# The tensor engine's modulation sub-block product (`ada_sub`): operands, passes and PSUM rows used

A Trainium2 kernel in raw Bass, reviewed for correctness before it was run.

## The reference

~~~python
import jax, jax.numpy as jnp
from jax import lax
import numpy as np
D_MODEL = 2048
BATCH = 1
SEQ = 256
DEPTH = 2
DEC_BATCH = 8
DEC_SEQ = 16
PAST_LEN = 512
CHUNK = 64
N_MIXERS = 2
N_SB_LAYERS = (DEPTH + 1) // 2
N_POOL_LAYERS = DEPTH // 2
N_HEADS = 16
HEAD_DIM = D_MODEL // N_HEADS
Q_BLOCK = 128
POOL_WINDOWS = (2, 4, 8, 16)
N_POOL_GROUPS = len(POOL_WINDOWS)
POOL_GROUP = D_MODEL // N_POOL_GROUPS
POOL_STATE = max(POOL_WINDOWS) - 1
D_FF = -(-8 * D_MODEL // (3 * 256)) * 256
N_MOD = 6
EPS = 1e-6
kernel_name = 'stickbreak_pool_streaming_encoder_step'
def rms_norm(x, g):
    xf = x.astype(jnp.float32)
    y = xf * lax.rsqrt(jnp.mean(xf * xf, axis=-1, keepdims=True) + EPS)
    return (y * g.astype(jnp.float32)).astype(x.dtype)
def ada_modulation(c, w, b):
    mod = jax.nn.silu(c) @ w + b
    return [m[:, None, :] for m in jnp.split(mod, N_MOD, axis=-1)]
def qkv_project(h, w_qkv, g_q, g_k):
    b, t, _ = h.shape
    qkv = (h @ w_qkv).reshape(b, t, 3, N_HEADS, HEAD_DIM)
    q = rms_norm(qkv[:, :, 0], g_q)
    k = rms_norm(qkv[:, :, 1], g_k)
    return q, k, qkv[:, :, 2]
def stick_breaking(q, k, v, q_pos, k_pos):
    z = jnp.einsum('bqhd,bkhd->bhqk', q, k, preferred_element_type=jnp.float32) * (HEAD_DIM ** -0.5)
    causal = k_pos[None, :] < q_pos[:, None]
    ls_neg = jax.nn.log_sigmoid(-z)
    log_1m = jnp.where(causal, ls_neg, 0.0)
    later = lax.cumsum(log_1m, axis=3, reverse=True) - log_1m
    weights = jnp.where(causal, jnp.exp(z + ls_neg + later), 0.0)
    return jnp.einsum('bhqk,bkhd->bqhd', weights.astype(v.dtype), v)
def sb_prompt(q, k, v):
    t = q.shape[1]
    outs = []
    for start in range(0, t, Q_BLOCK):
        end = min(start + Q_BLOCK, t)
        outs.append(stick_breaking(q[:, start:end], k[:, :end], v[:, :end],
                                   jnp.arange(start, end), jnp.arange(end)))
    return jnp.concatenate(outs, axis=1)
def sb_sample(q, k, v, k_past, v_past):
    p, t = k_past.shape[1], q.shape[1]
    k_all = jnp.concatenate([k_past, k], axis=1)
    v_all = jnp.concatenate([v_past, v], axis=1)
    return stick_breaking(q, k_all, v_all, p + jnp.arange(t), jnp.arange(p + t))
def pool_mixer(u, history, n_hist, w_pool, pool_scale):
    t = u.shape[1]
    seq = jnp.concatenate([history, u], axis=1)
    csum = jnp.cumsum(seq.astype(jnp.float32), axis=1)
    csum = jnp.pad(csum, ((0, 0), (1, 0), (0, 0)))
    csum_end = csum[:, POOL_STATE + 1:POOL_STATE + 1 + t]
    pos = jnp.arange(t)
    outs = []
    for g, w in enumerate(POOL_WINDOWS):
        sl = slice(g * POOL_GROUP, (g + 1) * POOL_GROUP)
        csum_start = csum[:, POOL_STATE + 1 - w:POOL_STATE + 1 - w + t, sl]
        count = jnp.minimum(n_hist + pos + 1, w).astype(jnp.float32)[None, :, None]
        mean = (csum_end[..., sl] - csum_start) / count
        diff = (mean - u[..., sl].astype(jnp.float32)).astype(u.dtype)
        outs.append(diff @ w_pool[g])
    out = jnp.concatenate(outs, axis=-1) * pool_scale
    return out, seq[:, -POOL_STATE:]
def swiglu(h, w_gate, w_up, w_down):
    return (jax.nn.silu(h @ w_gate) * (h @ w_up)) @ w_down
def trunk(x, c, k_cache, v_cache, pool_cache, w_ada, b_ada, g_mix, g_ffn, w_qkv, g_q, g_k, w_o,
          w_pool, pool_scale, w_gate, w_up, w_down):
    b, t, _ = x.shape
    is_sample = k_cache is not None
    n_hist = k_cache.shape[2] if is_sample else 0
    new_k, new_v, new_pool = [], [], []
    for i in range(DEPTH):
        shift1, scale1, gate1, shift2, scale2, gate2 = ada_modulation(c, w_ada[i], b_ada[i])
        h = rms_norm(x, g_mix[i]) * (1.0 + scale1) + shift1
        j = i // N_MIXERS
        if i % N_MIXERS == 0:
            q, k, v = qkv_project(h, w_qkv[j], g_q[j], g_k[j])
            o = sb_sample(q, k, v, k_cache[j], v_cache[j]) if is_sample else sb_prompt(q, k, v)
            mix = o.reshape(b, t, D_MODEL) @ w_o[j]
            new_k.append(k)
            new_v.append(v)
        else:
            hist = pool_cache[j] if is_sample else jnp.zeros((b, POOL_STATE, D_MODEL), h.dtype)
            mix, st = pool_mixer(h, hist, n_hist, w_pool[j], pool_scale[j])
            new_pool.append(st)
        x = x + gate1 * mix
        h = rms_norm(x, g_ffn[i]) * (1.0 + scale2) + shift2
        x = x + gate2 * swiglu(h, w_gate[i], w_up[i], w_down[i])
    return x, jnp.stack(new_k), jnp.stack(new_v), jnp.stack(new_pool)
def setup_inputs(seed: int = 0) -> dict:
    key = jax.random.key(seed)
    ks = jax.random.split(key, 24)
    f32 = jnp.float32
    nrm = lambda k, shape, s: jax.random.normal(k, shape, f32) * s
    return {
        'x_prompt': nrm(ks[0], (BATCH, SEQ, D_MODEL), 1.0),
        'x_sample': nrm(ks[1], (DEC_BATCH, DEC_SEQ, D_MODEL), 1.0),
        'c_prompt': nrm(ks[2], (BATCH, D_MODEL), 1.0),
        'c_sample': nrm(ks[3], (DEC_BATCH, D_MODEL), 1.0),
        'cache_k': nrm(ks[4], (N_SB_LAYERS, DEC_BATCH, PAST_LEN, N_HEADS, HEAD_DIM), 1.0),
        'cache_v': nrm(ks[5], (N_SB_LAYERS, DEC_BATCH, PAST_LEN, N_HEADS, HEAD_DIM), 1.0),
        'state_pool': nrm(ks[6], (N_POOL_LAYERS, DEC_BATCH, POOL_STATE, D_MODEL), 1.0),
        'w_ada': nrm(ks[7], (DEPTH, D_MODEL, N_MOD * D_MODEL), 0.5 * D_MODEL ** -0.5),
        'b_ada': nrm(ks[8], (DEPTH, N_MOD * D_MODEL), 0.01),
        'g_mix': 1.0 + nrm(ks[9], (DEPTH, D_MODEL), 0.01),
        'g_ffn': 1.0 + nrm(ks[10], (DEPTH, D_MODEL), 0.01),
        'w_qkv': nrm(ks[11], (N_SB_LAYERS, D_MODEL, 3 * D_MODEL), D_MODEL ** -0.5),
        'g_q': 1.0 + nrm(ks[12], (N_SB_LAYERS, HEAD_DIM), 0.01),
        'g_k': 1.0 + nrm(ks[13], (N_SB_LAYERS, HEAD_DIM), 0.01),
        'w_o': nrm(ks[14], (N_SB_LAYERS, D_MODEL, D_MODEL), D_MODEL ** -0.5),
        'w_pool': nrm(ks[15], (N_POOL_LAYERS, N_POOL_GROUPS, POOL_GROUP, POOL_GROUP), POOL_GROUP ** -0.5),
        'pool_scale': 1.0 + nrm(ks[16], (N_POOL_LAYERS, D_MODEL), 0.1),
        'w_gate': nrm(ks[17], (DEPTH, D_MODEL, D_FF), D_MODEL ** -0.5),
        'w_up': nrm(ks[18], (DEPTH, D_MODEL, D_FF), D_MODEL ** -0.5),
        'w_down': nrm(ks[19], (DEPTH, D_FF, D_MODEL), D_FF ** -0.5),
    }
def reference(x_prompt, x_sample, c_prompt, c_sample, cache_k, cache_v, state_pool,
              w_ada, b_ada, g_mix, g_ffn, w_qkv, g_q, g_k, w_o, w_pool, pool_scale,
              w_gate, w_up, w_down):
    y_prompt, k_prompt, v_prompt, pool_prompt = trunk(
        x_prompt, c_prompt, None, None, None, w_ada, b_ada, g_mix, g_ffn, w_qkv, g_q, g_k, w_o,
        w_pool, pool_scale, w_gate, w_up, w_down)
    y_sample, k_sample, v_sample, pool_sample = trunk(
        x_sample, c_sample, cache_k, cache_v, state_pool, w_ada, b_ada, g_mix, g_ffn, w_qkv, g_q, g_k,
        w_o, w_pool, pool_scale, w_gate, w_up, w_down)
    return (y_prompt, y_sample, k_prompt, v_prompt, pool_prompt, k_sample, v_sample, pool_sample)
_drawn_inputs = setup_inputs
def setup_inputs(seed=0):
    import zlib
    import numpy as np
    out = dict(_drawn_inputs(seed))
    spreads = {}
    factors = {'b_ada': 3.338, 'g_mix': 5.613, 'g_ffn': 8.0, 'g_q': 8.0, 'g_k': 5.506}
    for name, (base, spread) in spreads.items():
        noise = np.random.default_rng([zlib.crc32(name.encode()), seed]).standard_normal(out[name].shape)
        drawn = base * np.exp(spread * noise) if base else spread * noise
        out[name] = __import__('jax').numpy.asarray(drawn.astype(out[name].dtype))
    for name, factor in factors.items():
        out[name] = (out[name] * factor).astype(out[name].dtype)
    return out
~~~

## The kernel before

This version passed the check below.

Parts that the change does not touch are left out, as marked.

~~~python
from contextlib import ExitStack, contextmanager
import numpy as np
import concourse.bass as bass
from concourse import mybir
f32 = mybir.dt.float32
f32r = mybir.dt.float32r
bf16 = mybir.dt.bfloat16
ACT = mybir.ActivationFunctionType
ALU = mybir.AluOpType
AX = mybir.AxisListType
ds = bass.ds
P = 128
D = 2048
KT = D // P
NH, HD = 16, 128
PROMPT, STREAMS, STEP = 256, 8, 16
SAMPLE = STREAMS * STEP
TOK = PROMPT + SAMPLE
TT = TOK // P
PAST = 512
PKT = PAST // P
FF = 5632
CHUNKS = FF // 512
NC = 1 + STREAMS
NMOD = 6
MODT = NMOD * D // P
STATE = 15
WINDOWS = (2, 4, 8, 16)
EPS = 1e-6
SCALE = HD ** -0.5
HG = 4
HQ = 4 * STEP
WIN = P + STEP
W_ADA = 0
W_QKV = 8
W_O = W_QKV + 6 * HG
W_FFN0 = W_O + 8
W_POOL = W_FFN0 + 5 * CHUNKS
W_FFN1 = W_POOL + 1
W_REST1 = W_FFN1 + 5
W_END = W_REST1 + 3 * (CHUNKS - 1)
ADA_QKV, ADA_O, ADA_FFN = 8, 8 + 3 * HG, 8 + 3 * HG + 4
ADA_LAST = ADA_FFN + 2 * CHUNKS
R_O, R_FFN0, R_POOL = 0, 4, 4 + 4 * CHUNKS
R_FFN1 = R_POOL + 4
R_END = R_FFN1 + 4 * CHUNKS
SHIFT1, SCALE1, GATE1, SHIFT2, SCALE2, GATE2 = (i * KT for i in range(NMOD))
EXT = STATE + PROMPT + STREAMS * (STATE + STEP)
C18 = 2 * NC
C32 = 32
class Tally:
    def __init__(self, sem):
# ... lines 53 to 70 left out
def encoder_step(nc, x_prompt, x_sample, c_prompt, c_sample, cache_k, cache_v, state_pool,
# ... lines 72 to 76 left out
    with ctx:
        sem_of = {}
        def sem(name):
            sem_of[name] = ctx.enter_context(nc.semaphore(name))
            return sem_of[name]
        q_scratch = nc.dram_tensor("q_scratch", (TOK, D), f32).ap()
# ... lines 83 to 86 left out
        def nxt(name, shape, dt=f32):
# ... lines 88 to 90 left out
            return at(o, name, shape, dt), o
        x, _ = nxt("x", [P, KT, TOK])
        h_hi, H0 = nxt("h_hi", [P, KT, TOK], f32r)
        h_lo, _ = nxt("h_lo", [P, KT, TOK], f32r)
        raw, RAW = nxt("raw", [P, 4, 4, 512])
        w_hi, R1 = nxt("w_hi", [P, 4, 4, 512], f32r)
        w_lo, _ = nxt("w_lo", [P, 4, 4, 512], f32r)
        act_f, R2 = nxt("act_f", [P, 4, TOK])
        act_hi, _ = nxt("act_hi", [P, 4, TOK], f32r)
        act_lo, _ = nxt("act_lo", [P, 4, TOK], f32r)
        modT, _ = nxt("modT", [P, 2, MODT, NC])
        par, _ = nxt("par", [P, 2 * MODT + 5 * KT])
        coef, _ = nxt("coef", [P, KT, NC])
        c18, _ = nxt("c18", [P, KT * C18 + 48], f32r)
        c32, _ = nxt("c32", [P, KT, C32], bf16)
        ident, _ = nxt("ident", [P, P])
        ones, _ = nxt("ones", [P, P])
        tri, _ = nxt("tri", [P, P])
        mask, _ = nxt("mask", [P, 512])
        fold, _ = nxt("fold", [C18, NC])
        mod18, MOD = nxt("mod18", [C18, 512])
        fold32, _ = nxt("fold32", [P, NC])
        gqk, _ = nxt("gqk", [P, 2, HD])
        rsb, _ = nxt("rsb", [P, TOK])
# ... lines 115 to 118 left out
        mod128 = at(MOD, "mod128", [P, 512])
        w_top = at(R1, "w_top", [P, 4, 2, 4, 512], bf16)
        w_mid = at(R1 + 32768, "w_mid", [P, 4, 4, 512])
        c_rest = at(H0 + 42496, "c_rest", [P, 2, KT, NC])
        xrow = at(H0, "xrow", [P, TT, D])
        crow = at(H0 + 24576, "crow", [NC, D])
        csil = at(H0 + 32768, "csil", [NC, D])
        prow = at(H0 + 40960, "prow", [96, 3, P])
        yrow = at(H0, "yrow", [P, TT, D])
# ... lines 128 to 153 left out
        bank = ctx.enter_context(nc.psum_tensor("bank", [P, 8, 512], f32))
# ... lines 155 to 197 left out
        def per_stream(m, n=4):
            return m[:, :, 1:NC].unsqueeze(3).to_broadcast([P, n, STREAMS, STEP])
        def ext_views(t, n=2):
            s = t[:, 0:n, STATE + PROMPT:EXT].rearrange("p k (b t) -> p k b t", b=STREAMS)
            return t[:, 0:n, STATE:STATE + PROMPT], s[:, :, :, STATE:STATE + STEP], s[:, :, :, 0:STATE]
        def half(t, q):
            return t[:, 4 * q:4 * q + 4].rearrange("p (i b) k n -> p i (b k n)", i=2)
        def mid_top(s):
            return w_mid[:, s].bitcast(bf16).rearrange("p k (n two) -> p k n two", two=2)[:, :, :, 1]
        parG = par[:, 2 * MODT:]
        c_hi = c18[:, 0:KT * C18].rearrange("p (k c) -> p k c", c=C18)
        hist_rows = state_pool[0].rearrange("b t n -> (b t) n")
        def norm_plan(n):
            layer, ffn = n // 2, n % 2
            return (SCALE2 if ffn else SCALE1), (SHIFT2 if ffn else SHIFT1), KT * (2 * ffn + layer), layer
        def unit(W, n):
            return W + n // 4, n % 4
# ... lines 215 to 222 left out
        XR, HR = (0, 4, 8, 16), (0, 4, 8, 8)
        STAT_BANK = (5, 2, 4, 4)
        block = ctx.enter_context(nc.Block())
        @block.sync
        def _(sp):
            def load(W, s, src, first=False):
                if not first:
                    sp.wait_ge(lo_ready, 4 * W + s - 3)
                sp.dma_start(raw[:, s], src).then_inc(raw_loaded[s], 16)
            def load_ada(W, layer, j, first=False):
                for s in range(4):
# ... lines 234 to 247 left out
            def load_cache(col, j, ahead=0):
                src = (cache_k if j < 8 else cache_v)[0, j % 8].rearrange("(k p) h d -> p k (h d)", p=P)
                sp.dma_start(raw[:, j % 4], src[:, :, ahead:][:, :, ds(col, 512)]).then_inc(kv_loaded[j % 4], 16)
            def load_tok(col, ahead=0):
                cols = ds(col, 512)
# ... lines 253 to 282 left out
            for s in range(4):
                sp.wait_ge(kv_used, 16 * HG - 3 + s)
                src = ada_src(0, ADA_O, s // 2) if s % 2 else o_rows(0, s // 2)
                sp.dma_start(raw[:, s], src).then_inc(raw_loaded[s], 16)
            for i in range(4):
                for j in range(4):
# ... lines 289 to 293 left out
            def load_mixed(W, layer, c, a):
                for i, w in enumerate((w_gate, w_up)):
                    for j in range(4):
                        load_pair(W + 2 * i, j, rows(w[layer, j * 512:(j + 1) * 512, ds(c * 512, 512)]), 1, a + i)
# ... lines 298 to 316 left out
            with sp.Fori(0, CHUNKS - 1) as c:
                W = W_REST1 + c * 3
# ... lines 319 to 330 left out
        def _(pool):
# ... lines 332 to 350 left out
            do(pool.memset(fold[:], 0.0))
            for off in (0, NC):
                do(pool.affine_select(out=fold[:], in_=fold[:], compare_op=ALU.not_equal, fill=1.0, base=-off,
                                      pattern=[[-1, NC]], channel_multiplier=1))
            do(pool.memset(fold32[:], 0.0))
            for j in range(4):
                for r in range(3):
                    do(pool.affine_select(out=fold32[:], in_=fold32[:], compare_op=ALU.not_equal, fill=1.0,
                                          base=-(C32 * j + NC * r), pattern=[[-1, NC]], channel_multiplier=1))
            for i in range(4):
                do(pool.iota(icount[:, i, :], pattern=[[1, 16]], base=1, channel_multiplier=0,
# ... lines 362 to 388 left out
        def _(act):
            step = Tally(act_step)
            def hi(W, subs, first=False):
                for s in subs:
                    act.wait_ge(raw_loaded[s], 16 * W + 16)
                    if not first:
                        act.wait_ge(sub_used, 4 * W + s - 3)
                    act.activation(w_hi[:, s], raw[:, s], ACT.Copy).then_inc(hi_ready, 1)
            def top(W, subs):
                for s in subs:
                    act.wait_ge(raw_loaded[s], 16 * W + 16)
                    act.wait_ge(sub_used, 4 * W + s - 3)
                    act.activation(w_top[:, s, 0], raw[:, s], ACT.Copy).then_inc(hi_ready, 1)
            def mixed(W, n):
                W, s = unit(W, n)
# ... lines 404 to 407 left out
            def dense(W, n):
                W, s = unit(W, n)
                hi(W, [s])
            def mod_out(used, a, acc_bank, first=False, three=True):
                act.wait_ge(sub_used, used)
                if not first:
                    act.wait_ge(ada_t, a)
                if three:
                    act.activation(mod128[:], bank[:, acc_bank, :], ACT.Copy).then_inc(mod_ready, 1)
                else:
                    act.activation(mod18[:], bank[0:C18, acc_bank, :], ACT.Copy).then_inc(mod_ready, 1)
            def norm_stats(n):
                for g in range(4):
# ... lines 421 to 446 left out
            act.dma_start(crow[0:1], c_prompt).then_inc(c_loaded, 16)
            act.dma_start(crow[1:NC], c_sample).then_inc(c_loaded, 16)
            for t in range(TT):
                src = x_prompt[0, t * P:(t + 1) * P] if t < 2 else x_sample.rearrange("b t n -> (b t) n")
                act.dma_start(xrow[:, t], src).then_inc(x_loaded, 16)
            for i in range(2):
                act.dma_start(prow[:, i], b_ada[i].rearrange("(a n) -> a n", n=P)).then_inc(par_loaded, 16)
            for i, g in enumerate((g_mix, g_ffn)):
                for l in range(2):
                    r = KT * (2 * i + l)
                    act.dma_start(prow[r:r + KT, 2], g[l].rearrange("(a n) -> a n", n=P)).then_inc(par_loaded, 16)
            act.dma_start(prow[4 * KT:5 * KT, 2], pool_scale[0].rearrange("(a n) -> a n", n=P)).then_inc(par_loaded, 16)
            for i, g in enumerate((g_q, g_k)):
                act.dma_start(gqk[:, i], g[0:1, :].to_broadcast([P, HD])).then_inc(gqk_loaded, 16)
            act.wait_ge(c_loaded, 32)
# ... lines 462 to 504 left out
            def qkv_block(n, last):
                g, i = n // 3, n % 3
                W = W_QKV + 2 * n
# ... lines 508 to 533 left out
            with loop(act, 0, HG, {step: 8}) as g:
# ... lines 535 to 542 left out
                def values_hi(b):
                    j = 8 + b
                    act.wait_ge(kv_loaded[j % 4], 64 * g + 16 * (j // 4) + 16)
                    for i in range(2):
                        if i == 0 and b >= 2:
                            act.wait_ge(half_used, 8 * g + b - 1)
                        else:
                            act.wait_ge(kv_used, 16 * g + j - 1)
                        act.activation(s_hi[:, j % 2, 2 * i:2 * i + 2, :], raw[:, j % 4, 2 * i:2 * i + 2, :], ACT.Copy).then_inc(cache_hi, 1)
                def query_hi(b):
                    if b >= 2:
# ... lines 554 to 621 left out
            for i in range(4):
                W = W_O + 2 * i
# ... lines 624 to 707 left out
        def _(dve):
# ... lines 709 to 711 left out
            def lo(W, subs):
                for s in subs:
                    dve.wait_ge(hi_ready, 4 * W + s + 1)
                    dve.tensor_tensor(w_lo[:, s], raw[:, s], w_hi[:, s].bitcast(f32), ALU.subtract).then_inc(lo_ready, 1)
            def mid(W, s):
                dve.wait_ge(hi_ready, 4 * W + s + 1)
                dve.tensor_tensor(w_mid[:, s], raw[:, s], w_top[:, s, 0], ALU.subtract).then_inc(lo_ready, 1)
                dve.wait_ge(lo_ready, 4 * W + s + 1)
                dve.tensor_tensor(w_top[:, s, 1], w_mid[:, s], mid_top(s), ALU.subtract).then_inc(top_rest, 1)
            def mixed(W, n):
                W, s = unit(W, n)
# ... lines 723 to 729 left out
            def mod_in(a, layer, j, t_bank):
                dve.wait_ge(ada_t, a + 1)
                bias = par[:, ds(MODT * layer + 4 * j, 4)].unsqueeze(2).to_broadcast([P, 4, NC])
                dve.tensor_tensor(modT[:, layer, ds(4 * j, 4), :],
                                  bank[:, t_bank, 0:4 * NC].rearrange("p (k c) -> p k c", k=4),
                                  bias, ALU.add).then_inc(ada_done, 1)
            def norm_coef(n):
                scale, _, gain, layer = norm_plan(n)
                dve.wait_ge(ada_done, (8, 20, 46, 46)[n])
                step.mark(dve.scalar_tensor_tensor(coef[:], modT[:, layer, scale:scale + KT, :], 1.0,
                                                   parG[:, gain:gain + KT].unsqueeze(2).to_broadcast([P, KT, NC]),
                                                   ALU.add, ALU.mult))
            def norm_root(n):
# ... lines 743 to 785 left out
            ADD = 5
            def c_pieces():
                c_all, left = c_rest[:, 0], c_rest[:, 1]
                dve.memset(c32[:], 0.0).then_inc(c32_ready, 1)
                dve.wait_ge(c32_ready, 1)
                dve.tensor_copy(c32[:, :, 0:NC], c_all).then_inc(c32_ready, 1)
                dve.wait_ge(c32_ready, 2)
                dve.tensor_tensor(left, c_all, c32[:, :, 0:NC], ALU.subtract).then_inc(c32_ready, 1)
                dve.wait_ge(c32_ready, 3)
                dve.tensor_copy(c32[:, :, NC:2 * NC], left).then_inc(c32_ready, 1)
                dve.wait_ge(c32_ready, 4)
                dve.tensor_tensor(c32[:, :, 2 * NC:3 * NC], left, c32[:, :, NC:2 * NC], ALU.subtract).then_inc(c32_ready, 1)
            dve.memset(c18[:, KT * C18:].bitcast(f32), 0.0).then_inc(c18_ready, 1)
            dve.wait_ge(const_ready, 1)
            for i, w in enumerate(WINDOWS):
                step.mark(dve.tensor_scalar(icount[:, i], icount[:, i], float(w), None, ALU.min))
            own()
            step.mark(dve.reciprocal(icount[:], icount[:]))
            dve.wait_ge(cT_done, 1)
            cT = bank[:, 6, 0:KT * NC].rearrange("p (k c) -> p k c", c=NC)
            dve.tensor_copy(c_hi[:, :, 0:NC], cT).then_inc(c18_ready, 1)
            dve.wait_ge(c18_ready, 2)
            dve.tensor_tensor(c_hi[:, :, NC:C18], cT, c_hi[:, :, 0:NC].bitcast(f32), ALU.subtract).then_inc(c18_ready, 1)
            dve.tensor_copy(c_rest[:, 0], cT).then_inc(c18_ready, 1)
            lo(0, range(4))
            dve.wait_ge(parT_done, 1)
            dve.tensor_copy(par[:], bank[:, 7, 0:2 * MODT + 5 * KT]).then_inc(par_ready, 1)
            lo(1, range(3))
            for i in range(0, 12, 2):
# ... lines 815 to 859 left out
            def qkv_block(n, last):
                W = W_QKV + 2 * n
# ... lines 862 to 886 left out
            with loop(dve, 0, HG, {step: 8}) as g:
# ... lines 888 to 892 left out
                def cache_rest(j):
                    for i in range(2):
# ... lines 895 to 898 left out
                        else:
                            src = raw[:, j % 4, 2 * i:2 * i + 2, :]
                        dve.tensor_tensor(s_lo[:, j % 4, 2 * i:2 * i + 2, :], src, s_hi[:, j % 2, 2 * i:2 * i + 2, :].bitcast(f32),
                                          ALU.subtract).then_inc(cache_lo, 1)
# ... lines 903 to 977 left out
                for b in range(5, STREAMS):
                    cache_rest(8 + b); out_past(b - 2)
                out_past(6)
                out_past(7)
                dve.wait_ge(opast_taken, 8 * g + 8)
                dve.wait_ge(oself_taken, 2 * g + 2)
                dve.tensor_tensor(o_f[:], o_f[:], o_new[:], ALU.add).then_inc(group_done, 1)
                dve.wait_ge(ofhi_ready, g + 1)
                k = ds(g * 4, 4)
                dve.tensor_tensor(h_lo[:, k, PROMPT:TOK], o_f[:], h_hi[:, k, PROMPT:TOK].bitcast(f32), ALU.subtract).then_inc(o_split, 1)
            own()
            for n in range(4):
                mixed(W_O, n)
            for i in range(4):
                W = W_O + 2 * i
                mixed(W, 4)
                if i:
                    mod_in(ADA_O + i - 1, 0, ADA_O + i - 1, other_half(i))
                for n in range(5, 10):
                    mixed(W, n)
                if i < 3:
                    mixed(W, 10)
                dve.wait_ge(sub_used, 4 * W + 7)
                if i:
                    dve.wait_ge(residual_taken, i)
                add_quad(4 * (i % 2), 4 * i, 0, GATE1)
                if i < 3:
                    mixed(W, 11)
            mod_in(ADA_O + 3, 0, ADA_O + 3, other_half(3))
            norm_coef(1)
            norm_root(1)
            norm_apply(1, W_FFN0, BETWEEN_1)
            def times_up(c, used):
                dve.wait_ge(gate_taken, c + 1)
                for m in range(4):
                    if m < 3:
                        dve.wait_ge(up_tile, 3 * c + m + 1)
                    else:
                        dve.wait_ge(sub_used, used)
                    dve.tensor_tensor(act_f[:, m], act_f[:, m], bank[:, m, 0:TOK], ALU.mult).then_inc(act_f_ready, 1)
            def down_add(used, s, r, layer):
                dve.wait_ge(sub_used, used)
                dve.wait_ge(residual_taken, r + s)
                add_quad(down_bank(s), 4 * s, layer, GATE2)
            def mixed_chunk(W, c, a, layer, r, following):
                for n in range(4, 12):
                    mixed(W, n)
                mod_in(a, 1, a - 24, 4)
                for n in range(12, 16):
                    mixed(W, n)
                dense(W, 16); dense(W, 17)
                times_up(c, 4 * W + 15)
                dense(W, 18)
                mod_in(a + 1, 1, a - 23, 3)
                dense(W, 19)
                dve.wait_ge(ada_done, a + 2)
                for s in range(4):
                    down_add(4 * W + 17 + s, s, r, layer)
                    following(W, 20 + s)
            def dense_chunk(W, c, r, last=False):
                for n in range(4, 11):
                    dense(W, n)
                times_up(c, 4 * W + 8)
                dense(W, 11)
                for s in range(4):
                    if not last:
                        dense(W, 12 + s)
                    down_add(4 * W + 9 + s, s, r, 1)
            with loop(dve, 0, CHUNKS - 1, {step: 4 * ADD}) as c:
                mixed_chunk(W_FFN0 + c * 5, c, ADA_FFN + c * 2, 0, R_FFN0 + c * 4, mixed)
            mixed_chunk(W_FFN0 + 5 * (CHUNKS - 1), CHUNKS - 1, ADA_FFN + 2 * (CHUNKS - 1), 0, R_FFN0 + 4 * (CHUNKS - 1), dense)
            norm_coef(2)
            norm_root(2)
            gate = modT[:, 1, GATE1:GATE1 + KT, :]
            step.mark(dve.tensor_tensor(gate, gate, parG[:, 4 * KT:5 * KT].unsqueeze(2).to_broadcast([P, KT, NC]), ALU.mult))
            def pooled(s):
                dve.wait_ge(sub_used, 4 * W_POOL + s + 1)
                dve.wait_ge(residual_taken, R_POOL + s)
                add_quad(4, 4 * s, 1, GATE1)
            u_p, u_s, _ = ext_views(ext)
            def mixer_input(j):
                own()
                if j:
                    dve.wait_ge(dif_ready, j)
                    dve.wait_ge(uT_done, j)
                xp, xs = quads(x, 2 * j, 2)
                if j == 0:
                    step.mark(dve.memset(ext[:, :, 0:STATE], 0.0))
                step.mark(dve.tensor_tensor(u_p, xp, rsb[:, 0:PROMPT].unsqueeze(1).to_broadcast([P, 2, PROMPT]), ALU.mult))
                rs_s = rsb[:, PROMPT:TOK].rearrange("p (b t) -> p b t", b=STREAMS).unsqueeze(1).to_broadcast([P, 2, STREAMS, STEP])
                dve.tensor_tensor(u_s, xs, rs_s, ALU.mult).then_inc(xr_ready, 1)
                dve.wait_ge(xr_ready, 8 + j + 1)
                step.mark(dve.tensor_tensor(u_s, u_s, per_stream(coef[:, 2 * j:2 * j + 2, :], 2), ALU.mult))
                own()
                dve.tensor_tensor(u_s, u_s, per_stream(modT[:, 1, SHIFT1 + 2 * j:SHIFT1 + 2 * j + 2, :], 2), ALU.add).then_inc(hs_ready, 1)
            mixer_input(0)
            for j in range(8):
                g, w = j // 2, WINDOWS[j // 2]
                dve.wait_ge(hs_ready, 8 + j + 1)
                dve.wait_ge(hist_taken, j + 1)
                dve.wait_ge(u_ready, j + 1)
                if j:
                    dve.wait_ge(dif_split, j)
                src, span = ext, 1
                for dst in (sum_a, sum_b, sum_a, sum_b)[:g + 1]:
                    n0 = 2 * span - 1
                    step.mark(dve.tensor_tensor(dst[:, :, n0:EXT], src[:, :, n0:EXT], src[:, :, n0 - span:EXT - span], ALU.add))
                    own()
                    src, span = dst, 2 * span
                s_p, s_s, _ = ext_views(src)
                dif = sum_b if src is sum_a else sum_a
                d_p = dif[:, :, 0:PROMPT]
                d_s = dif[:, :, PROMPT:TOK].rearrange("p k (b t) -> p k b t", b=STREAMS)
                for k in range(2):
                    step.mark(dve.scalar_tensor_tensor(d_s[:, k], s_s[:, k], 1.0 / w, u_s[:, k], ALU.mult, ALU.subtract))
                step.mark(dve.scalar_tensor_tensor(d_p[:, :, 16:], s_p[:, :, 16:], 1.0 / w, u_p[:, :, 16:], ALU.mult, ALU.subtract))
                step.mark(dve.tensor_tensor(d_p[:, :, 0:16], s_p[:, :, 0:16], icount[:, g].unsqueeze(1).to_broadcast([P, 2, 16]), ALU.mult))
                own()
                dve.tensor_tensor(d_p[:, :, 0:16], d_p[:, :, 0:16], u_p[:, :, 0:16], ALU.subtract).then_inc(dif_ready, 1)
                if j < 7:
                    mixer_input(j + 1)
                if j >= 3 and j % 2:
                    pooled(g - 1)
            pooled(3)
            dve.wait_ge(pool_stored, 16 * 9 * 8)
            norm_coef(3)
            norm_root(3)
            norm_apply(3, W_FFN1, BETWEEN_3)
            mixed_chunk(W_FFN1, CHUNKS, ADA_LAST, 1, R_FFN1, dense)
            with loop(dve, 0, CHUNKS - 2, {step: 4 * ADD}) as c:
                dense_chunk(W_REST1 + c * 3, c + (CHUNKS + 1), R_FFN1 + 4 + c * 4)
            dense_chunk(W_REST1 + 3 * (CHUNKS - 2), 2 * CHUNKS - 1, R_FFN1 + 4 * (CHUNKS - 1), last=True)
            for i in range(0, 12, 2):
                t, q = i % TT, i // TT
                dve.wait_ge(yT_done, i + 1)
                dve.tensor_copy(yrow[:, t, q * 512:(q + 1) * 512], bank[:, i % 6]).then_inc(y_dve, 1)
        @block.tensor
        def _(pe):
            def product(out, w, wl, a, al, start, stop):
                pe.matmul(out, w, a, start=start, stop=False)
                pe.matmul(out, w, al, start=False, stop=False)
                return pe.matmul(out, wl, a, start=False, stop=stop)
            def ada_block(W, a, acc_bank, first=False):
                if not first:
                    pe.wait_ge(mod_ready, a)
                for s in range(4):
                    pe.wait_ge(lo_ready, 4 * W + s + 1)
                    for k in range(4):
                        kt = 4 * s + k
                        lhs = c18[:, kt * C18:kt * C18 + 66]
                        pe.matmul(bank[0:66, acc_bank, :], lhs, w_hi[:, s, k], start=(kt == 0), stop=False)
                        last = pe.matmul(bank[0:66, acc_bank, :], lhs, w_lo[:, s, k], start=False, stop=(kt == KT - 1))
                    last.then_inc(sub_used, 1)
            def ada_sub(W, n, a, j, acc_bank):
                W, s = unit(W, n)
                if j == 0:
                    pe.wait_ge(mod_ready, a)
                pe.wait_ge(top_rest, 4 * (a - ADA_QKV) + j + 1)
                for k in range(4):
                    kt = 4 * j + k
                    for piece, w in enumerate((w_top[:, s, 0, k], mid_top(s)[:, k], w_top[:, s, 1, k])):
                        i = 3 * kt + piece
                        q = C32 * (i % 4)
                        last = pe.matmul(bank[q:q + C32, acc_bank, :], c32[:, kt], w, start=(i < 4), stop=(i >= 3 * KT - 4))
                last.then_inc(sub_used, 1)
            def ada_turn(a, t_bank, first=False, three=True):
                pe.wait_ge(mod_ready, a + 1)
                if not first:
                    pe.wait_ge(ada_done, a)
                for t in range(4):
                    out, cols = bank[:, t_bank, t * NC:(t + 1) * NC], slice(t * P, (t + 1) * P)
                    if three:
                        last = pe.matmul(out, mod128[:, cols], fold32[:], start=True, stop=True)
                    else:
                        last = pe.matmul(out, mod18[:, cols], fold[:], start=True, stop=True)
                last.then_inc(ada_t, 1)
            def norm_stats(n):
                stat_bank = STAT_BANK[n]
                for g in range(4):
                    pe.wait_ge(quad_summed, 4 * n + g + 1)
                    last = pe.matmul(bank[:, stat_bank, 0:TOK], ones[:], sq_sum[:, g], start=(g == 0), stop=(g == 3))
                last.then_inc(sq_used, 1)
            def to_features(W, n, b0, act_h, act_l, k0, start, stop):
                W, s = unit(W, n)
                pe.wait_ge(lo_ready, 4 * W + s + 1)
                for k in range(4):
                    for m in range(4):
                        cols = slice(m * P, (m + 1) * P)
                        last = product(bank[:, b0 + m, 0:TOK], w_hi[:, s, k, cols], w_lo[:, s, k, cols],
                                       act_h[:, k0 + k, :], act_l[:, k0 + k, :], start and k == 0, stop and k == 3)
                last.then_inc(sub_used, 1)
            def tile_features(W, n, m, b0, act_h, act_l, k0, start, stop):
                W, s = unit(W, n)
                pe.wait_ge(lo_ready, 4 * W + s + 1)
                cols = slice(m * P, (m + 1) * P)
                for k in range(4):
                    last = product(bank[:, b0 + m, 0:TOK], w_hi[:, s, k, cols], w_lo[:, s, k, cols],
                                   act_h[:, k0 + k, :], act_l[:, k0 + k, :], start and k == 0, stop and k == 3)
                return last
            def to_tokens(W, n, b0, j):
                W, s = unit(W, n)
                pe.wait_ge(lo_ready, 4 * W + s + 1)
                pe.wait_ge(h_ready, j + 1)
                for k in range(4):
                    kt = 4 * j + k
                    for t in range(TT):
                        cols = slice(t * P, (t + 1) * P)
                        out = bank[:, b0 + t, :]
                        pe.matmul(out, h_hi[:, kt, cols], w_hi[:, s, k], start=(kt == 0), stop=False)
                        pe.matmul(out, h_hi[:, kt, cols], w_lo[:, s, k], start=False, stop=False)
                        last = pe.matmul(out, h_lo[:, kt, cols], w_hi[:, s, k], start=False, stop=(kt == KT - 1))
                last.then_inc(sub_used, 1)
            pe.wait_ge(const_ready, 1)
            pe.wait_ge(silu_c, 1)
            for k in range(KT):
                last = pe.transpose(bank[:, 6, k * NC:(k + 1) * NC], csil[:, k * P:(k + 1) * P], ident[0:NC, 0:NC])
            last.then_inc(cT_done, 1)
            pe.wait_ge(c18_ready, 4)
            ada_block(0, 0, 6, first=True)
            pe.wait_ge(par_loaded, 16 * 7)
            for i, n in enumerate((96, 96, 80)):
                last = pe.transpose(bank[:, 7, i * 96:i * 96 + n], prow[0:n, i], ident[0:n, 0:n])
            last.then_inc(parT_done, 1)
            pe.wait_ge(x_loaded, 16 * TT)
            for i in range(12):
                t, q = i // 4, i % 4
                if i >= 6:
                    pe.wait_ge(xT_act if i % 2 else xT_dve, (i - 6) // 2 + 1)
                for k in range(4):
                    c = (4 * q + k) * P
                    last = pe.transpose(bank[:, i % 6, k * P:(k + 1) * P], xrow[:, t, c:c + P], ident[:])
                last.then_inc(xT_done, 1)
            pe.wait_ge(par_ready, 1)
            ada_turn(0, 7, first=True, three=False)
            pe.wait_ge(xT_dve, 6)
            pe.wait_ge(xT_act, 6)
            norm_stats(0)
            with pe.Fori(1, 8) as a:
                ada_block(a, a, 6)
                ada_turn(a, 7, three=False)
            def qkv_block(n):
                g, i = n // 3, n % 3
                W, a = W_QKV + 2 * n, ADA_QKV + n
                if i == 2:
                    pe.wait_ge(qk_taken, 2 * g + 1)
                elif g:
                    if i == 0:
                        pe.wait_ge(qk_taken, 2 * g)
                    else:
                        pe.wait_ge(v_taken, g)
                for j in range(4):
                    to_tokens(W, 2 * j, qkv_half(n), j)
                    if j == 0 and n:
                        ada_turn(a - 1, 7)
                    if j == 0 and not n:
                        pe.wait_ge(c32_ready, 5)
                    ada_sub(W, 2 * j + 1, a, j, 6)
            for n in range(3 * HG):
                qkv_block(n)
            ada_turn(ADA_O - 1, 7)
            with pe.Fori(0, HG) as g:
                pe.wait_ge(tok_loaded, 80 * g + 80)
                pe.wait_ge(group_done, g + 1)
                for i, done in ((1, kturn_done), (0, qkT_done)):
                    for h in range(4):
                        for t in range(TT):
                            last = pe.transpose(bank[:, 4 * i + h, t * P:(t + 1) * P],
                                                tok[:, i, t, h * HD:(h + 1) * HD], ident[:])
                    last.then_inc(done, 1)
                def turn_keys(b):
                    pe.wait_ge(kv_loaded[b % 4], 64 * g + 16 * (b // 4) + 16)
                    for i in range(2):
                        if b:
                            pe.wait_ge(cache_lo, 32 * g + 2 * b - 1 + i)
                        for h in (2 * i, 2 * i + 1):
                            for k in range(PKT):
                                last = pe.transpose(bank[:, 4 + h, k * P:(k + 1) * P], raw[:, b % 4, k, h * HD:(h + 1) * HD], ident[:])
                        last.then_inc(turned, 1)
                def past_scores(b):
                    pe.wait_ge(cache_lo, 32 * g + 2 * b + 2)
                    pe.wait_ge(q_split, 8 * g + b + 1)
                    if b:
                        pe.wait_ge(zrow_ready, 8 * g + b)
                    else:
                        pe.wait_ge(zself_taken, 2 * g + 1)
                    for h in range(4):
                        win = q_win[:, b % 2, h * P:(h + 1) * P]
                        pe.matmul(bank[:, 0, :], win, s_hi[:, b % 2, h], start=(h == 0), stop=False)
                        last = pe.matmul(bank[:, 0, :], win, s_lo[:, b % 4, h], start=False, stop=(h == 3))
                    last.then_inc(kv_used, 1)
                def turn_scores(b):
                    pe.wait_ge(zrow_ready, 8 * g + b + 1)
                    if b:
                        pe.wait_ge(zpast_taken, 8 * g + b)
                    for k in range(PKT):
                        last = pe.transpose(bank[:, 1, k * P:(k + 1) * P], z_row[:, b % 2, k * P:(k + 1) * P], ident[:])
                    last.then_inc(zpast_done, 1)
                def past_sums(q):
                    pe.wait_ge(later_ready, 2 * g + q + 1)
                    pe.wait_ge(t_ready, 4 * g + 2 + q)
                    for i in range(2):
                        pe.matmul(bank[:, 2 + i, :], tri[:], sp_buf[:, i, :], start=True, stop=False)
                        last = pe.matmul(bank[:, 2 + i, :], ones[:], half(later, q)[:, i], start=False, stop=True)
                    last.then_inc(tri_done, 1)
                def past_values(b):
                    j = 8 + b
                    pe.wait_ge(cache_lo, 32 * g + 2 * j + 2)
                    pe.wait_ge(w_split, 8 * g + b + 1)
                    if b >= 2:
                        pe.wait_ge(orow_ready, 8 * g + b - 1)
                    out = bank[:, (4, 7)[b % 2], :]
                    for k in range(PKT):
                        pe.matmul(out, w_st[:, b % 2, k], s_hi[:, j % 2, k], start=(k == 0), stop=False)
                        last = pe.matmul(out, w_st[:, b % 2, k], s_lo[:, j % 4, k], start=False, stop=(k == PKT - 1))
                        if k == 1:
                            last.then_inc(half_used, 1)
                    last.then_inc(kv_used, 1)
                def turn_out(b):
                    pe.wait_ge(orow_ready, 8 * g + b + 1)
                    if b >= 2:
                        pe.wait_ge(opast_taken, 8 * g + b - 1)
                    for h in range(4):
                        last = pe.transpose(bank[:, 5 + b % 2, h * P:(h + 1) * P], o_row[:, b % 2, h * P:(h + 1) * P], ident[:])
                    last.then_inc(opast_done, 1)
# ... lines 1302 to 1476 left out
INPUTS = ["x_prompt", "x_sample", "c_prompt", "c_sample", "cache_k", "cache_v", "state_pool", "w_ada",
          "b_ada", "g_mix", "g_ffn", "w_qkv", "g_q", "g_k", "w_o", "w_pool", "pool_scale", "w_gate",
          "w_up", "w_down"]
OUTPUTS = [(1, PROMPT, D), (STREAMS, STEP, D), (1, 1, PROMPT, NH, HD), (1, 1, PROMPT, NH, HD),
           (1, 1, STATE, D), (1, STREAMS, STEP, NH, HD), (1, STREAMS, STEP, NH, HD),
           (1, STREAMS, STATE, D)]
def kernel(**inputs):
# ... lines 1484 to 1487 left out
    for name in INPUTS:
        a = np.ascontiguousarray(inputs[name])
        arrays[f"in_{name}"] = a
        args.append(nc.dram_tensor(f"in_{name}", a.shape, mybir.dt.from_np(a.dtype), kind="ExternalInput").ap())
    for i, shape in enumerate(OUTPUTS):
        args.append(nc.dram_tensor(f"out_{i}", shape, f32, kind="ExternalOutput").ap())
# ... lines 1494 to 1497 left out
~~~

## The change

The change simplifies the modulation product that is interleaved with the QKV, output and feed-forward weights. Twelve bf16 products per sub-block, built from three pieces of the weight and three packed pieces of `c`, become four plain fp32 matmuls of `c_rest[:, 0, kt]` with `raw[:, s, k]`. Each of the four k tiles accumulates over j in its own 32-partition quadrant, and the existing fold in `ada_turn` adds the quadrants. It aims at fp32 accuracy with fewer tensor instructions.

~~~diff
--- before.py
+++ after.py
@@ -1134,12 +1134,10 @@
                     pe.wait_ge(mod_ready, a)
                 pe.wait_ge(top_rest, 4 * (a - ADA_QKV) + j + 1)
                 for k in range(4):
                     kt = 4 * j + k
-                    for piece, w in enumerate((w_top[:, s, 0, k], mid_top(s)[:, k], w_top[:, s, 1, k])):
-                        i = 3 * kt + piece
-                        q = C32 * (i % 4)
-                        last = pe.matmul(bank[q:q + C32, acc_bank, :], c32[:, kt], w, start=(i < 4), stop=(i >= 3 * KT - 4))
+                    q = C32 * (k % 4)
+                    last = pe.matmul(bank[q:q + NC, acc_bank, :], c_rest[:, 0, kt], raw[:, s, k], start=(j == 0), stop=(j == 3))
                 last.then_inc(sub_used, 1)
             def ada_turn(a, t_bank, first=False, three=True):
                 pe.wait_ge(mod_ready, a + 1)
                 if not first:
~~~

## The check

The check is the build for the chip, then a run in the instruction-level simulator with its race detector on. The run must end, and the outputs must be finite and agree with the reference within bounds. The ways it can end:

A. it passes
B. a data race: two accesses to the same memory (SBUF, PSUM or DRAM) that nothing orders, a PSUM bank conflict among them
C. a semaphore race: a wait that different increments can meet, or an increment or clear that is not ordered with a wait and can change what the wait sees
D. deadlock or hang: instructions wait on each other for ever, whether the build finds the cycle, the simulator stops, or the run times out
E. NaN or inf turns up in an output or on the way
F. wrong values: finite, but they differ from the reference by more than the check allows
G. a read of memory that was never written or still holds another tile's data, or an access out of bounds
H. the build refuses the kernel: no space, an operand or instruction that the hardware rules do not allow, or a check of the builder such as low-precision accumulation
I. the chip stops the program with an error

## The review, before the run

**`raw` as a matmul operand (least trust).** Before the change, no PE instruction of the modulation path shown read `raw`. ACT read it in `top`, and DVE read it in the first instruction of `mid`. The loader's release reflects that: `load` waits `sp.wait_ge(lo_ready, 4 * W + s - 3)` and then starts a DMA into `raw[:, s]`.

Take the first `ada_sub`: `W_QKV` = 8, unit 1, so W = 8 and s = 1.
- The first instruction of `mid` raises `lo_ready` to 4·8+1+1 = 34.
- The next load into `raw[:, 1]`, with W = 9, waits for 4·9+1−3 = 34. SP may therefore overwrite the slot as soon as that subtraction ends.
- PE waits `top_rest` ≥ 1, which `mid` raises in a later instruction, after `lo_ready` is already 34. Only then does PE read `raw[:, 1, k]`.

The release thus precedes the new read, and no wait in the visible loader covers PE. `sub_used` gates ACT's next `top` or `hi`, but not the DMA. PE also runs `to_tokens` (36 matmuls of 512 columns) before each of these reads, so the overwrite is likely as well as permitted. Every `ada_sub` trip that has a later load into its slot has the same hole. The opposite direction is safe: raw_loaded → `top` → `hi_ready` → `mid` → `top_rest` → PE.

**`c_rest` lifetime.** It lies at `H0 + 42496`. `h_lo` starts at H0 + 24576 with 1536 bytes per k tile, so `c_rest[:, 0]` (576 bytes) covers `h_lo[:, 11]` columns 256–383 and `h_lo[:, 12]` columns 0–15. It was scratch for `c_pieces`, and the durable copy was `c32`.

The first normalisation writes those `h_lo` tiles. For n = 0, `to_tokens` at j = 2 waits `h_ready` ≥ 3, so the later `ada_sub` calls read normalised residuals as `c`. From n = 1 on all of it is overwritten. The j = 0 read may also race with the DVE write, depending on where unit 1's `mid` falls among the omitted normalisation lines.

**PSUM rows.** The matmuls now write only `bank[q:q + NC]`, rows 0–8 of each quadrant. `mod_out` still copies all of `bank[:, acc_bank, :]`, and `fold32` still has ones at rows 0–26 of each quadrant. Clearing written-bits leaves the data of unwritten rows alone, as the Trainium skill's PSUM page states.

Rows 9–26 of the lower quadrants therefore bring in old sums from `ada_block` (`bank[0:66]`). In rows 66–127 of bank 6, only columns 0–143 were written earlier, by the `csil` transposes. The rest of rows 73–95 and 105–127 was never written, and the copy would read it. This happens only after j = 3 of the first block, later than the first `raw` conflict.

**Checked and found safe.**
- Accumulation flags: each quadrant gets one `start` at j = 0 and one `stop` at j = 3, with no second group in that bank and quadrant.
- Sum over K: the four quadrants together cover kt 0–15, and `fold32` adds them.
- Counts: `last.then_inc(sub_used, 1)` still fires once per sub-block. `mod_ready`, `ada_t` and `ada_done` are unchanged, so no wait is starved.
- Shapes and dtypes: both operands are fp32 with K = 128, M = 9 and N = 512, which is one bank. Quadrant starts 0, 32, 64 and 96 were already used. No build refusal is apparent.
- `w_top` and `w_mid` are still produced but no longer read by PE; their reuse stays gated by `sub_used`.
- Numerics: a plain fp32 product would be accurate enough if its operands were intact.

**Order of failures.** The unordered `raw` access comes at the first `ada_sub`, before `mod_out` copies the unwritten rows and long before outputs are compared.

A 0.02, B 0.80, C 0.01, D 0.01, E 0.05, F 0.04, G 0.04, H 0.02, I 0.01

Forecast: B

## The result

The version failed with a data race.

~~~text
RaceCondition: Single-core race (core 0)
READ(raw_52) without proper synchronization with prior op WRITE(raw_52) that updates raw_loaded1 to 160, but this READ only waited on raw_loaded1 >= 144. The prior op is SDMA packets on HWDGE queue of SP (qSPDynamicHW) engines 0,1,2,3,4,5,6,7,8,9,10,11,12,13,14,15 (#37 on engine 0).
Prior Instruction I-168 :  SP DMACopy wait:S[lo_ready]>=34 out=[dt.float32@raw_52_set+2048:[[8192, 128], [512, 4], [1, 512]]] in=[dt.float32@in_w_ada_set+12587008:[[12288, 128], [1572864, 4], [1, 512]]] queue=qSPDynamicHW mode=Copy oob_is_err=True cce_op=AluOpType.bypass single_packet=False ant_dge_precooked=True  update:S[raw_loaded1]+=16
Current Instruction I-5242 :  PE Matmult wait:S[top_rest]>=1 out=[dt.float32@bank_set+3072:[[4096, 9], [1, 512]]] in=[dt.float32@raw_52_set+2048:[[8192, 128], [1, 512]], dt.float32@c_rest_79_set:[[288, 128], [1, 9]]] start_tensor_calc=True stop_tensor_calc=False tile_size=(128, 32) tile_position=(0, 0) 
Prior Instruction Traceback:
  File
~~~

## Why

**Place.** The fault is the new operand in `ada_sub`: `last = pe.matmul(bank[q:q + NC, acc_bank, :], c_rest[:, 0, kt], raw[:, s, k], ...)`. It makes PE a reader of the weights in `raw`, and the loader's release does not count PE.

**Which read.** The output at `bank_set+3072` is 6·512 elements along, so bank 6. The operand at `raw_52_set+2048` is 4·512 along, so s = 1 and k = 0. `c_rest_79_set` at offset 0 is kt = 0, and `wait:S[top_rest]>=1` gives a = `ADA_QKV` = 8 and j = 0. This is the first matmul of the first `ada_sub`, unit (W, s) = (8, 1).

**Which write.**
- The loader waits `sp.wait_ge(lo_ready, 4 * W + s - 3)`. For W = 9, s = 1 that is 34, as the message prints.
- ACT's wait is `16 * W + 16`. W = 8 gives 144 and W = 9 gives 160, the two values in the message.
- The source offset 12587008 is 1024·12288 + 4096: layer 0 of `w_ada`, rows from 1024, columns from 8·512. These are the rows that `ada_sub` wants at j = 2.

**Order of events.** ACT's `top` and the first `tensor_tensor` of `mid` read the slot. That subtraction raises `lo_ready` to 4·8+1+1 = 34, which frees SP to refill the slot. Only afterwards does the second instruction of `mid` raise `top_rest` to 1 and let PE start.

PE therefore knows that the load ending at 144 landed, through ACT and DVE, but nothing orders it before or after the load that ends at 160.

The earlier version was sound here. PE read `w_top` and `mid_top(s)`, whose reuse waits for `sub_used`. The last shown reader of `raw` in this path was the subtraction that raises `lo_ready`.

**Repair.** None is shown. The smallest one the evidence supports is to restore the removed loop over `w_top[:, s, 0, k]`, `mid_top(s)[:, k]` and `w_top[:, s, 1, k]` with `c32[:, kt]`. That gives back the text that passed. It cures the fault, because PE no longer reads `raw` there. As a repair it is not run.

Keeping the fp32 read could use a loader wait that PE raises after its read, for the refill in the message `sp.wait_ge(sub_used, 4 * W + s - 3)` beside its `lo_ready` wait. For (9, 1) this is 34, the value `sub_used` reaches when unit (8, 1) ends. The same goes for every other DMA that refills a slot `ada_sub` has read, in `load_cache` too, which also writes `raw` and whose callers are left out. Not run.

That wait would not settle two other hazards of the same hunk:
- `c_rest[:, 0]` lies over columns 256–383 of `h_lo[:, 11]` and the start of `h_lo[:, 12]`.
- Only rows `q:q + NC` are written, while `mod_out` copies all 128 and `fold32` sums 27 rows per quadrant.

The `start` and `stop` flags and the quadrant choice play no part in the reported race.

**Not settled.** The run stopped at the first race. Whether the `c_rest` overlap or the unwritten rows would also be reported is not run. Nor does the message say whether PE read old or new bytes.

## On a chip

Yes, it could do harm: nothing shown keeps the DMA from replacing the j = 0 weights in `raw[:, 1]` with the j = 2 rows before or while PE reads them, which would give wrong modulation values, possibly varying from run to run. This rests on the kernel's waits and on the Trainium skill's architecture page, which says engines synchronise only through semaphores and that unsynchronised access to the same memory is a real hazard; no chip run is shown.

## The review in hindsight

The review was right in letter, place and numbers. The deciding step was to ask what frees the newly read buffer and to compare that with what starts the new reader: "`lo_ready` to 4·8+1+1 = 34" against "PE waits `top_rest` ≥ 1, which `mid` raises in a later instruction". The message repeats both waits. It also expected this read to come before `mod_out`, and the run stopped at this read.

One sentence goes further than the printed code: "Every `ada_sub` trip that has a later load into its slot has the same hole." The feed-forward blocks load through `load_pair`, whose body is left out, so the claim is supported for loads that go through `load`, whose wait is printed, and for the one load in the message. The findings on `c_rest` and on the unwritten PSUM rows have arithmetic behind them, but the run settled neither.

## What to carry to other kernels

When a change makes an engine read a staging buffer directly instead of a derived copy, find every wait that lets a later DMA into that buffer and check whether it can be met before the new read has finished. A semaphore that meant "the last reader is done" goes stale once a later reader is added. Compare the increment that frees the slot with the one that starts the reader: if the first fires no later than the second, it cannot cover the new read, and something else must order the refill after that read.
